# A change to a kernel

A Trainium2 kernel in raw Bass. Each change is traced through the code before it is run; then its result is given, and at the end why.

## The inputs

From the reference program:

~~~python
D_MODEL = 1024
BATCH = 1
SEQ = 2048
DEPTH = 1
DEC_BATCH = 8
DEC_SEQ = 1
PAST_LEN = 4096
PAGE_SIZE = 128
GLA_HEADS = 4
GLA_DV = D_MODEL // 2 // GLA_HEADS
GLA_DK = GLA_DV // 2
GLA_WIDTH = GLA_HEADS * GLA_DV
GLA_KWIDTH = GLA_HEADS * GLA_DK
GLA_RANK = 16
GLA_TAU = 16.0
GLA_CHUNK = 64
SWA_HEADS = 8
SWA_HD = 64
SWA_KV_HEADS = 2
SWA_GROUP = SWA_HEADS // SWA_KV_HEADS
SWA_WIDTH = SWA_HEADS * SWA_HD
SWA_KVWIDTH = SWA_KV_HEADS * SWA_HD
WINDOW = 128
MIX_WIDTH = GLA_WIDTH + SWA_WIDTH
EPS = 1e-6
NEG_INF = -1e30
SPLITS = (GLA_KWIDTH, GLA_KWIDTH, GLA_WIDTH, GLA_WIDTH, GLA_RANK,
          SWA_WIDTH, SWA_KVWIDTH, SWA_KVWIDTH, SWA_WIDTH)
IN_WIDTH = sum(SPLITS)
SPLIT_POINTS = [int(o) for o in np.cumsum(SPLITS)[:-1]]
kernel_name = "hymba_gla_swa_sink_step"
_drawn_inputs = setup_inputs
def setup_inputs(seed: int = 0) -> dict:
    key = jax.random.key(seed)
    ks = jax.random.split(key, 16)
    w_buf = min(WINDOW, PAST_LEN)
    f32 = jnp.float32
    return {
        "x_prompt": jax.random.normal(ks[0], (BATCH, SEQ, D_MODEL), f32),
        "x_sample": jax.random.normal(ks[1], (DEC_BATCH, DEC_SEQ, D_MODEL), f32),
        "state_gla": 0.5 * jax.random.normal(ks[2], (DEPTH, DEC_BATCH, GLA_HEADS, GLA_DK, GLA_DV), f32),
        "cache_win_k": jax.random.normal(ks[3], (DEPTH, DEC_BATCH, w_buf, SWA_KV_HEADS, SWA_HD), f32),
        "cache_win_v": jax.random.normal(ks[4], (DEPTH, DEC_BATCH, w_buf, SWA_KV_HEADS, SWA_HD), f32),
        "norm_in": 1.0 + 0.01 * jax.random.normal(ks[5], (DEPTH, D_MODEL), f32),
        "w_in": jax.random.normal(ks[6], (DEPTH, D_MODEL, IN_WIDTH), f32) * D_MODEL ** -0.5,
        "w_gate_up": jax.random.normal(ks[7], (DEPTH, GLA_RANK, GLA_KWIDTH), f32) * GLA_RANK ** -0.5,
        "b_gate": 0.1 * jax.random.normal(ks[8], (DEPTH, GLA_KWIDTH), f32),
        "gla_norm": 1.0 + 0.01 * jax.random.normal(ks[9], (DEPTH, GLA_DV), f32),
        "attn_sinks": 0.5 * jax.random.normal(ks[10], (DEPTH, SWA_HEADS), f32),
        "w_out": jax.random.normal(ks[11], (DEPTH, MIX_WIDTH, D_MODEL), f32) * MIX_WIDTH ** -0.5,
        "norm_f": 1.0 + 0.01 * jax.random.normal(ks[12], (D_MODEL,), f32),
    }
def setup_inputs(seed=0):
    import zlib
    import numpy as np
    out = dict(_drawn_inputs(seed))
    spreads = {}
    factors = {'norm_in': 3.645, 'gla_norm': 40.334, 'attn_sinks': 64.0, 'norm_f': 33.31}
    for name, (base, spread) in spreads.items():
        noise = np.random.default_rng([zlib.crc32(name.encode()), seed]).standard_normal(out[name].shape)
        drawn = base * np.exp(spread * noise) if base else spread * noise
        out[name] = __import__('jax').numpy.asarray(drawn.astype(out[name].dtype))
    for name, factor in factors.items():
        out[name] = (out[name] * factor).astype(out[name].dtype)
    return out
~~~

## The kernel

This version passes the check below. Parts that the changes do not touch are left out, as marked.

~~~python
from contextlib import ExitStack
import concourse.bass as bass
from concourse import mybir
F32 = mybir.dt.float32
F16 = mybir.dt.float16
BF16 = mybir.dt.bfloat16
I32 = mybir.dt.int32
ALU = mybir.AluOpType
ACT = mybir.ActivationFunctionType
AX = mybir.AxisListType
P = 128
D = 1024
DT = D // P
# ... lines 14 to 18 left out
HG, DK, DV = 4, 64, 128
FT = HG * DK // P
KVH, GRP, HD = 2, 4, 64
RANK = 16
GROUPS = [("gqk", 512), ("sq", 512), ("sklow", 272), ("gv", 512), ("gg", 512), ("sg", 512)]
COL = {}
_c = 0
for _name, _n in GROUPS:
    COL[_name] = _c
    _c += _n
IN_W = _c
OUT_GROUPS = 2
NG = len(GROUPS) + OUT_GROUPS
# ... lines 32 to 38 stand in the diff
P_TOP = float(2 ** 14)
V_UNIT = float(2.0 ** -15)
SCORE_FLOOR = float(2.0 ** -60)
# ... lines 42 to 48 stand in the diff
    def __init__(self, off, j=None):
        self.off, self.j = off, j
        self.p = off % 2
    @property
    def n(self):
        return self.off if self.j is None else self.j * 2 + self.off
    def __add__(self, d):
        return Tile(self.off + d, self.j)
    @property
    def static(self):
        return self.j is None
    @property
    def tokens(self):
        return NS if self.static and self.off == NT else P
    @property
    def sample(self):
        return self.static and self.off == NT
class Events:
    def __init__(self, sem, names):
        self.sem, self.names = sem, names
# ... lines 69 to 73 left out
class Ring:
    def __init__(self, banks, full, freed, order, tail=None, head=None, last=None):
        self.banks, self.full, self.freed, self.order = banks, full, freed, order
# ... lines 77 to 87 left out
    def bank(self, name, t):
        if self._in_head(t):
            return self.banks[self.head.index((name, t.off)) % 2]
        return self.banks[(len(self.order) * t.p + self._index(name, t)) % 2]
# ... lines 92 to 96 left out
    def wait_freed(self, eng, name, t):
# ... lines 98 to 102 left out
        total = sum(1 for _, w in self.order if w == who)
# ... lines 104 to 117 left out
def bcast(ap, axis, n):
    ap = ap.unsqueeze(axis)
    shape = list(ap.shape)
    shape[axis] = n
    return ap.broadcast_to(shape)
def hymba_step_kernel(nc, xT_d, xq_d, xsT_d, xs_d, w_d, gin_d, gout_d, wgu_d, bg_d, sink_d, normf_d, normfT_d,
                      state_d, kcT_d, vc_d, sinks_s_d, ident_d, tri_d, lvl_d, leafscan_d, band_d, older_d, window_d,
                      y_d, ys_d, Sp_d, kp_d, vp_d, Ss_d, ksT_d, vs_d):
    with ExitStack() as ctx:
        def sb(name, shape, dt=F32):
            return ctx.enter_context(nc.sbuf_tensor(name, shape, dt))
        def sem(name):
            return ctx.enter_context(nc.semaphore(name))
# ... lines 131 to 135 left out
        xT = sb("xT", [P, DT, P])
# ... lines 137 to 141 left out
        gv = sb("gla_v", [P, 2, HG * DV])
# ... lines 143 to 149 left out
        vsc = sb("win_v_unscale", [P, 1])
# ... lines 151 to 174 left out
        lsum = sb("decay_sum_leaf", [P, FT, P])
        ogT_hi = sb("ogT_hi", [P, DT, P], F16)
        ogT_lo = sb("ogT_lo", [P, DT, P], F16)
        junk = sb("junk", [P, D], BF16)
        glT = sb("g_lowT", [RANK, P])
        ident = sb("ident", [P, P])
# ... lines 181 to 185 left out
        lvlmask = sb("level_mask", [P, 4, DK])
        leafscan = sb("leaf_scan", [P, 2, P])
        diag = sb("rstd_diag", [P, P])
        gin = sb("norm_in", [P, DT])
        gout = sb("gla_norm", [P, DT])
        wgu = sb("w_gate_up", [RANK, HG * DK])
# ... lines 192 to 200 stand in the diff
        ones = sb("ones", [P, 1])
        xst = sb("x_stat", [P, 2, 8])
        ost = sb("o_stat", [P, 8, HG])
# ... lines 204 to 208 left out
        banks = [ctx.enter_context(nc.psum_tensor(f"bank{i}", [P, 512], F32)) for i in range(8)]
        accS, accG = banks[6], banks[7]
        const_in = sem("const_in")
        w_in_sem = [sem(f"w_staged_{i}") for i in range(4)]
        xT_in = sem("xT_in")
        xq_in = sem("xq_in")
# ... lines 215 to 222 stand in the diff
        w_hi_done = sem("w_hi_done")
        w_lo_done = sem("w_lo_done")
        first_in = sem("first_in")
# ... lines 226 to 228 left out
        pj = Ring(banks[0:2], sem("proj_full"), {"act": sem("proj_freed_act"), "dve": sem("proj_freed_dve")},
                  [("bc", "dve"), ("gqk", "act"), ("sq", "dve"), ("sklow", "dve"), ("gv", "dve"),
                   ("gg", "act"), ("sg", "act")],
                  [("bc", "dve"), ("gqk", "act"), ("sq", "act"), ("sklow", "dve"), ("gv", "dve"), ("low", "act"),
# ... lines 233 to 240 stand in the diff
                        ("y0", "dve"), ("y1", "dve")])
        tr = Ring(banks[4:6], sem("turn_full"), {"act": sem("turn_freed_act"), "dve": sem("turn_freed_dve")},
# ... lines 243 to 250 left out
        act_u = Events(sem("act_norm"), ["ssq", "ln", "exp", "hi"])
        dve_u = Events(sem("dve_norm"), ["ms", "n0", "n1", "rstd", "diag", "lo"])
# ... lines 253 to 255 left out
        pool_w = Events(sem("pool_win"), ["gs"])
# ... lines 257 to 267 left out
        dve_o = Events(sem("dve_out"), ["sg", "amw", "oms", "on0", "on1", "orstd", "gg", "am", "amc", "rsc", "gsc0",
# ... lines 269 to 314 left out
        def w_slice(g, w_in, w_out):
            if g < len(GROUPS):
                return w_in[:, :, COL[GROUPS[g][0]]:COL[GROUPS[g][0]] + GROUPS[g][1]]
            c = (g - len(GROUPS)) * D // OUT_GROUPS
            return w_out[:, :, c:c + D // OUT_GROUPS]
        def group_width(g):
# ... lines 321 to 326 stand in the diff
            s = LEVELS[l]
            b = bsum[:, :, :].rearrange("p f (b c) -> p (f b) c", c=2 * s)
            o = EX[:, l].rearrange("p f (b c) -> p (f b) c", c=2 * s)
            mid = b[:, :, s - 1:s].broadcast_to([P, FT * P // (2 * s), s])
# ... lines 331 to 337 left out
        def _(sp):
            def load_x(t):
                n = t.tokens
                if not (t.static and t.off < 1):
                    dve_u.wait(sp, "lo", t + -1)
                if t.sample:
                    sp.dma_start(xT[:, :, 0:n], xsT_d).then_inc(xT_in, 16)
# ... lines 345 to 349 left out
                src = xs_d if t.sample else xq_d[bass.ds(t.n, 1)].rearrange("a p c -> (a p) c")
                sp.dma_start(xq[0:n, :], src).then_inc(xq_in, 16)
            def load_w(i):
# ... lines 353 to 356 left out
                if before:
                    sp.wait_ge(w_hi_done, 2 * (before[-1] + 1))
# ... lines 359 to 367 left out
            for dst, src in ((gout[:, :], gout_d), (wgu[:, :], wgu_d), (bg[:, :], bg_d), (sink[:, :], sink_d), (normf[:, :], normf_d),
# ... lines 369 to 372 left out
                sp.dma_start(dst, src).then_inc(const_in, 16)
            for i in range(4, NG):
                load_w(i)
            sp.wait_ge(w_lo_done, NG)
# ... lines 377 to 404 left out
            for h in range(HG):
                r, f = DK * (h % 2), h // 2
                sp.dma_start(Sp_d[h], S_bd[r:r + DK, f, h % 2, :]).then_inc(tail_out, 16)
# ... lines 408 to 419 left out
        def _(pe):
# ... lines 421 to 427 left out
            def bc(t):
                n = t.tokens
                pj.wait_free(pe, "bc", t)
                dve_u.wait(pe, "diag", t)
                nc.tensor.matmul(pj.bank("bc", t)[:, 0:n], ones[0:n, :].broadcast_to([n, P]), diag[0:n, 0:n],
                                 start=True, stop=True).then_inc(pj.full, 1)
            def features(t, bank, at_, c0, ntile, step=P):
                n = t.tokens
                for f in range(ntile):
                    c = c0 + f * P
                    mm = split_product(bank[:, at_ + f * step:at_ + f * step + n],
                                       [(w_hi[:, d, c:c + P], w_lo[:, d, c:c + P],
                                         u_hi[:, t.p, d, 0:n], u_lo[:, t.p, d, 0:n]) for d in range(DT)])
                return mm
            def rows(t, bank, at_, c0, width, d0=0, d1=DT):
                n = t.tokens
                return split_product(bank[0:n, at_:at_ + width],
                                     [(u_hi[:, t.p, d, 0:n], u_lo[:, t.p, d, 0:n],
                                       w_hi[:, d, c0:c0 + width], w_lo[:, d, c0:c0 + width]) for d in range(d0, d1)],
                                     start=d0 == 0, stop=d1 == DT)
            def proj_rest(t, name, d0, d1=DT):
# ... lines 449 to 459 stand in the diff
                pj.wait_free(pe, name, t)
# ... lines 461 to 479 stand in the diff
                    mm.then_inc(pj.full, 1)
            def scores(t, pair):
# ... lines 482 to 484 left out
                if pair == 0:
                    pj.wait_freed(pe, "sq", t)
                    pj.wait_freed(pe, "sklow", t)
# ... lines 488 to 506 left out
            def values(t, u):
                if u == 0:
                    if t.static and t.off == 0:
                        pe.wait_ge(z_taken, 1)
                    else:
                        dve_o.wait(pe, "sg", t + -1)
# ... lines 513 to 523 left out
            def turn_low(t):
                tr.wait_free(pe, "glT", t)
                pj.wait_freed(pe, "sklow", t + 1)
# ... lines 527 to 682 left out
            def s_out_proj():
                bank = s_begin("y")
                after(pe, "dve_lo")
                for k in range(DT):
                    c = k * P
                    mm = split_product(bank[:, k * NS:k * NS + NS],
                                       [(wo_hi[:, f, c:c + P], wo_lo[:, f, c:c + P], s_ogh[:, f, :], s_ogl[:, f, :])
# ... lines 690 to 716 stand in the diff
                if not early:
                    proj(nxt, "gqk")
                    scores(t, 0)
                    proj(nxt, "sq")
# ... lines 721 to 727 stand in the diff
                values(t, 1)
# ... lines 729 to 738 stand in the diff
                level_scores(t, "L1", 0)
                values(t, 3)
# ... lines 741 to 755 stand in the diff
                proj_rest(nxt, "sg", 5)
                out_proj(t, 0)
                if not (t.static and t.off + 2 > NT):
                    bc(t + 2)
# ... lines 760 to 762 left out
            proj(S, "gqk")
# ... lines 764 to 803 left out
        def _(act):
# ... lines 805 to 814 left out
            def split_u(t):
                n = t.tokens
                pj.wait_freed(act, "bc", t)
                if not (t.static and t.off < 2):
                    pj.wait_full(act, "sg", t + -2)
                nc.scalar.copy(u_hi[:, t.p, :, 0:n], xT[:, :, 0:n]).then_inc(act_u.sem, 1)
            def take_qk(t):
# ... lines 822 to 825 left out
                nc.scalar.activation(gk[:, t.p, :, 0:n], bank[:, 2:4, 0:n], ACT.Identity,
                                     scale=inv[:, 0:1]).then_inc(pj.freed["act"], 1)
            def take_sq(t):
                n = t.tokens
                pj.wait_full(act, "sq", t)
                bank = pj.bank("sq", t)[:, :].rearrange("p (f c) -> p f c", f=4)
                if t.sample:
                    nc.scalar.activation(s_q[:, :, 0:n], bank[:, :, 0:n], ACT.Identity,
                                         scale=invq[:, 1:2]).then_inc(pj.freed["act"], 1)
                else:
                    nc.scalar.activation(q16[:, t.p, 0], bank, ACT.Identity, scale=V_UNIT).then_inc(act_q.sem, 1)
            def take_gate(t, g):
                n, name = t.tokens, ("gg", "sg")[g]
                pj.wait_full(act, name, t)
                if g == 0 and not (t.static and t.off == 0):
                    tr.wait_full(act, "og1", t + -1)
                nc.scalar.activation(gates[0:n, g * 512:g * 512 + 512], pj.bank(name, t)[0:n, :], ACT.Silu,
                                     scale=inv[0:n, 4 + g:5 + g]).then_inc(pj.freed["act"], 1)
# ... lines 844 to 846 left out
            def first_take_low():
                act.wait_ge(low_turned, 1)
                nc.scalar.copy(glT[:, :], accS[0:RANK, 0:P]).then_inc(low_taken, 1)
# ... lines 850 to 859 left out
            def decays(t):
# ... lines 861 to 865 left out
                nc.scalar.activation(EX[:, S_LEAFQ], EX[:, S_LEAFQ], ACT.Exp, scale=1 / TAU).then_inc(act_g.sem, 1)
                pool_g.wait(act, "D", t)
                dve_g.wait(act, "D", t)
                nc.scalar.activation(EX[:, 0:5], EX[:, 0:5], ACT.Exp, scale=1 / TAU).then_inc(act_g.sem, 1)
# ... lines 870 to 876 left out
            def probs_hi(t, u):
                tr.wait_full(act, f"pt{u}", t)
                if u >= 2:
                    pe_pv.wait(act, f"pv{u - 2}", t)
                elif not (t.static and t.off == 0):
                    pe_pv.wait(act, f"pv{u + 2}", t + -1)
                nc.scalar.activation(PT[:, u % 2, 0, 0], tr.bank(f"pt{u}", t)[:, 0:2 * P].rearrange(
                    "p (h c) -> p h c", h=2), ACT.Identity, scale=P_TOP).then_inc(act_p.sem, 1)
# ... lines 885 to 887 left out
            def take_kst(t):
                tr.wait_full(act, "KST", t)
                nc.scalar.copy(KST[:, :], tr.bank("KST", t)[:, 0:2 * P]).then_inc(tr.freed["act"], 1)
            def head_norm(t):
                n = t.tokens
                pe_o.wait(act, "o", t)
                for h in range(HG):
                    sq_ = nc.scalar.activation(junk[0:n, h * DV:h * DV + DV], accG[0:n, h * DV:h * DV + DV], ACT.Square,
                                               accum_out=ost[0:n, 0, h:h + 1])
# ... lines 897 to 900 left out
                nc.scalar.activation(ost[0:n, 3, :], ost[0:n, 2, :], ACT.Exp, scale=-0.5).then_inc(act_o.sem, 1)
            def take_out(t, g):
# ... lines 903 to 905 left out
                nc.scalar.copy(ogT_hi[:, 4 * g:4 * g + 4, 0:n], bank[:, :, 0:n]).then_inc(act_o.sem, 1)
            def final_norm(t):
                n = t.tokens
                at_ring.wait_freed(act, "y1", t)
                nc.scalar.activation(junk[0:n, :], xres[0:n, :], ACT.Square, accum_out=hst[0:n, 0:1]
                                     ).then_inc(act_o.sem, 1)
                dve_o.wait(act, "hms", t)
# ... lines 913 to 938 stand in the diff
            def s_low():
                pj.wait_full(act, "low", S)
                nc.scalar.copy(glT[:, 0:NS], pj.bank("low", S)[0:RANK, 0:NS]).then_inc(pj.freed["act"], 1)
            def s_take_gates():
                pj.wait_full(act, "gates", S)
                bank = pj.bank("gates", S)[:, 0:DT * NS].rearrange("p (d b) -> p d b", d=DT)
                nc.scalar.activation(s_gates[:, 0:4], bank[:, 0:4], ACT.Silu, scale=inv[:, 4:5])
                nc.scalar.activation(s_gates[:, 4:8], bank[:, 4:8], ACT.Silu, scale=inv[:, 5:6]
                                     ).then_inc(pj.freed["act"], 1)
# ... lines 948 to 963 left out
            def s_rsqrt(x, ln, out, ready, names):
# ... lines 965 to 967 left out
                s_step(out, ln, ACT.Exp, scale=-0.5)
            for dst, src in ((ident[:, :], ident_d), (gin[:, :], gin_d)):
                act.dma_start(dst, src).then_inc(first_in, 16)
# ... lines 971 to 997 stand in the diff
                if early:
                    log_gate(t)
                else:
                    take_qk(nxt)
                probs(t, 0)
# ... lines 1003 to 1017 stand in the diff
                probs(t, 3)
# ... lines 1019 to 1024 stand in the diff
                    square_rows(t + 2)
                head_norm(t)
                log_gate(nxt)
# ... lines 1028 to 1031 left out
                take_gate(nxt, 0)
# ... lines 1033 to 1064 left out
        def _(dve):
            V = nc.vector
            def rsqrt_step(ev, names, a, y0, tmp, y, t, gain=1.0):
                V.tensor_tensor(tmp, y0, y0, ALU.mult).then_inc(ev.sem, 1)
                ev.wait(dve, names[0], t)
                V.scalar_tensor_tensor(out=tmp, in0=tmp, scalar=-0.5 * gain, in1=a, op0=ALU.mult,
                                       op1=ALU.mult).then_inc(ev.sem, 1)
                ev.wait(dve, names[1], t)
                V.scalar_tensor_tensor(out=y, in0=tmp, scalar=1.5 * gain, in1=y0, op0=ALU.add,
                                       op1=ALU.mult).then_inc(ev.sem, 1)
                ev.wait(dve, names[2], t)
            def mean_square(t):
                s = xst[0:t.tokens, t.p]
                act_u.wait(dve, "ssq", t)
                V.tensor_scalar(s[:, 1:2], s[:, 0:1], 1.0 / D, EPS, ALU.mult, ALU.add).then_inc(dve_u.sem, 1)
# ... lines 1080 to 1086 stand in the diff
            def scale_u(t):
# ... lines 1088 to 1095 stand in the diff
                V.tensor_tensor(u_lo[:, t.p, :, 0:n], xT[:, :, 0:n], u_hi[:, t.p, :, 0:n],
                                ALU.subtract).then_inc(dve_u.sem, 1)
            def take_kv(t):
                n = t.tokens
                pj.wait_full(dve, "sklow", t)
                bank = pj.bank("sklow", t)
                if t.sample:
                    V.tensor_scalar(s_knew[:, :], bank[:, 0:n], inv[:, 2:3], None, ALU.mult)
                    V.tensor_scalar(s_vnew, bank[0:n, P:2 * P], inv[0:n, 2:3], None, ALU.mult)
                else:
                    k = k16[:, t.p]
                    V.tensor_scalar(k[:, 0, P:2 * P], bank[:, 0:P], V_UNIT, None, ALU.mult).then_inc(dve_k.sem, 1)
                    V.tensor_scalar(vf[:, t.p, :], bank[:, P:2 * P], V_UNIT, None, ALU.mult)
                    if t.static and t.off == NT - 1:
                        V.tensor_scalar(k_last, bank[:, 0:P], inv[:, 2:3], None, ALU.mult)
                    dve_k.wait(dve, "kh", t)
                    V.scalar_tensor_tensor(out=k[:, 1, P:2 * P], in0=bank[:, 0:P], scalar=V_UNIT,
                                           in1=k[:, 0, P:2 * P], op0=ALU.mult, op1=ALU.subtract)
                V.tensor_scalar(glow[0:n, t.p, :], bank[0:n, 2 * P:2 * P + RANK], inv[0:n, 2:3], None,
                                ALU.mult).then_inc(pj.freed["dve"], 1)
            def split_v(t):
                v = v16[:, t.p]
                pj.wait_freed(dve, "sklow", t)
                V.tensor_copy(v[:, 0], vf[:, t.p])
                V.tensor_tensor(vdiff[:, :], vf[:, 1 - t.p], vf[:, t.p], ALU.subtract).then_inc(dve_v.sem, 1)
                dve_v.wait(dve, "vd", t)
                V.tensor_tensor(v[:, 1], vf[:, t.p], v[:, 0], ALU.subtract)
                V.tensor_copy(v[:, 2], vdiff[:, :]).then_inc(dve_v.sem, 1)
                dve_v.wait(dve, "vh", t)
                V.tensor_tensor(v[:, 3], vdiff[:, :], v[:, 2], ALU.subtract).then_inc(dve_v.sem, 1)
            def take_sq(t):
                act_q.wait(dve, "qh", t)
                V.scalar_tensor_tensor(out=q16[:, t.p, 1], in0=pj.bank("sq", t)[:, :].rearrange(
                    "p (f c) -> p f c", f=GRP), scalar=V_UNIT, in1=q16[:, t.p, 0], op0=ALU.mult, op1=ALU.subtract
                                       ).then_inc(pj.freed["dve"], 1)
            def take_gv(t):
                n = t.tokens
                pj.wait_full(dve, "gv", t)
                V.tensor_scalar(gv[0:n, t.p, :], pj.bank("gv", t)[0:n, :], inv[0:n, 3:4], None,
                                ALU.mult).then_inc(pj.freed["dve"], 1)
            def take_z(t):
# ... lines 1137 to 1140 left out
                z.then_inc(tr.freed["dve"], 1)
# ... lines 1142 to 1264 left out
            def mean_heads(t):
                o = ost[0:t.tokens]
                act_o.wait(dve, "oss", t)
                V.tensor_scalar(o[:, 1, :], o[:, 0, :], 1.0 / DV, EPS, ALU.mult, ALU.add).then_inc(dve_o.sem, 1)
            def gate_gla(t):
# ... lines 1270 to 1273 left out
                pj.wait_freed(dve, "gg", t)
                for h in range(HG):
                    g = gates[0:n, h * DV:h * DV + DV]
                    gg = V.scalar_tensor_tensor(out=g, in0=accG[0:n, h * DV:h * DV + DV], scalar=o[:, 5, h:h + 1],
                                                in1=g, op0=ALU.mult, op1=ALU.mult)
                gg.then_inc(dve_o.sem, 1)
            def scale_rows(t):
                n = t.tokens
                a = amax[0:n]
                dve_o.wait(dve, "gg", t)
# ... lines 1284 to 1296 left out
            def take_out(t, g):
                n = t.tokens
                act_o.wait(dve, f"hi{g}", t)
                bank = tr.bank(f"og{g}", t)[:, :].rearrange("p (f c) -> p f c", f=4)
                V.tensor_tensor(ogT_lo[:, 4 * g:4 * g + 4, 0:n], bank[:, :, 0:n], ogT_hi[:, 4 * g:4 * g + 4, 0:n],
                                ALU.subtract).then_inc(tr.freed["dve"], 1)
            def residual(t, groups=range(OUT_GROUPS)):
# ... lines 1304 to 1306 left out
                for g in groups:
                    at_ring.wait_full(dve, f"y{g}", t)
                    x = xres[0:n, g * 512:g * 512 + 512]
                    V.scalar_tensor_tensor(out=x, in0=at_ring.bank(f"y{g}", t)[0:n, :], scalar=isc[0:n, g:g + 1],
                                           in1=x, op0=ALU.mult, op1=ALU.add).then_inc(at_ring.freed["dve"], 1)
            def final_norm(t):
# ... lines 1313 to 1315 left out
                V.tensor_scalar(h[:, 1:2], h[:, 0:1], 1.0 / D, EPS, ALU.mult, ALU.add).then_inc(dve_o.sem, 1)
                act_o.wait(dve, "hexp", t)
# ... lines 1318 to 1365 stand in the diff
                    lo.then_inc(w_lo_done, 1)
            S = Tile(NT)
            def s_done(ins):
                ins.then_inc(smp["dve"].sem, 1)
            def s_freed(ins):
                ins.then_inc(pj.freed["dve"], 1)
# ... lines 1372 to 1465 left out
            def s_split_out():
                after(dve, "dve_gg")
                pj.wait_freed(dve, "pv", S)
                s_done(V.tensor_reduce(s_am[:, 0, :], s_og.rearrange("p d b -> p b d"), AX.X, ALU.max,
                                       apply_absolute_value=True))
# ... lines 1471 to 1483 left out
            def s_residual():
# ... lines 1485 to 1490 left out
                half = DT // OUT_GROUPS
# ... lines 1492 to 1502 left out
            def s_final_norm():
                after(dve, "act_hexp")
                rsqrt_step(smp["dve"], ["hn0", "hn1", "hr"], s_hn[:, 1, :], s_hn[:, 3, :], s_hn[:, 4, :],
                           s_hn[:, 5, :], Tile(0))
                s_done(V.tensor_tensor(s_y, s_y, bcast(s_hn[:, 5, :], 1, DT), ALU.mult))
                after(dve, "dve_hn")
                s_done(V.tensor_tensor(s_y, s_y, bcast(normfT[:, :], 2, NS), ALU.mult))
            V.memset(ones[:, :], 1.0).then_inc(ones_set, 1)
            V.memset(k16[:, 0, :, 0:P], 0.0)
# ... lines 1512 to 1524 stand in the diff
                    first_take_z()
# ... lines 1526 to 1548 stand in the diff
                    V.tensor_scalar(nsig[:, :], invq[:, 1:2], inv[:, 2:3], -1.0 / (V_UNIT * V_UNIT), ALU.mult, ALU.mult
                                    ).then_inc(scored, 1)
                    dve.wait_ge(scored, 1)
# ... lines 1552 to 1570 stand in the diff
                    row_max(t, 1)
                if not early:
                    take_sq(nxt)
                take_pt(t, 0)
                take_pt(t, 1)
# ... lines 1576 to 1581 stand in the diff
                if not early:
                    take_kv(nxt)
# ... lines 1584 to 1587 left out
                if not early:
# ... lines 1589 to 1681 left out
def _columns():
    import numpy as np
    heads = np.concatenate([np.arange(HD) + HD * (GRP * kv + f) for f in range(GRP) for kv in range(KVH)])
    gq, gk, gv, gg, low, sq, sk, sv, sg = np.split(
        np.arange(IN_W), np.cumsum([256, 256, 512, 512, 16, 512, 128, 128]))
    return [np.concatenate([gq, gk]), sq[heads], np.concatenate([sk, sv, low]), gv, gg, sg[heads]], heads
def kernel(**inputs):
# ... lines 1689 to 1697 left out
    rows = lambda w: w.reshape(DT, P, -1).transpose(1, 0, 2).reshape(P, -1)
    half = D // OUT_GROUPS
# ... lines 1700 to 1760 left out
~~~

## The check

Each version is built for the chip and then run in the instruction-level simulator with its race detector on. The run must end, and the outputs must be finite and agree with the reference within bounds. A version can fail by a data race, a semaphore race, a deadlock, NaN or inf, wrong values, a read of memory that it has not written, or a refusal by the build. The simulator fills memory that was never written with NaN and refuses most reads of bytes that still belong to an earlier tile. The race detector takes semaphore waits and drains, with what follows from them, as order. Queue order serves between TensorE's matmuls and transposes, except in the row-tile case below; on another engine it does not order a compute instruction's write after an earlier compute instruction's read, whatever the distance. It also counts as data races, when nothing orders them, two engines on one PSUM bank and 32-partition quadrant, reads included; two matmuls from different row tiles of one tiling mode into one bank and quadrant; and two Pool instructions in which different Q7 cores both read or both write the same 16 partitions, the cores being counted from each operand's start partition. A wait on an engine's compute instruction covers its earlier compute instructions. Most reads of SBUF or PSUM bytes last written under another tensor's name are refused, padding included.

## Change 1, to the kernel above

~~~diff
--- before.py
+++ after.py
@@ -32,7 +32,7 @@
 LEVELS = (64, 32, 16, 8)
 LEAF = 8
 LEAF_FLOOR = -20.0
-U_SCALE = float(2 ** 10)
+U_TOP = float(2 ** 10)
 W_TOP = float(2 ** 15)
 EXP_ONE = float(2 ** 23)
 O_TOP = float(2 ** 14)
@@ -42,7 +42,6 @@
 LOG_EXP_SET = "natural_log_exp_and_others"
 PREP = [2, 0, 1, 3, 4, 5, 6, 7]
 STAGE_OF = [2, 3, 1, 0, 2, 3, 1, 0]
-SUM_ROWS = 4
 DVE_LEVELS = 2
 S_LEVEL, S_STATE, S_LEAFK, S_INTER, S_LEAFQ = 0, 4, 5, 6, 7
 class Tile:
@@ -192,9 +191,10 @@
         bg = sb("b_gate", [P, FT])
         sink = sb("sinks", [P, 8])
         nsink = sb("neg_sinks", [P, 8])
-        wabs = sb("w_abs", [P, 2, DT])
-        wsq = sb("w_squares", [P, 2, DT])
         wcol = sb("w_col", [P, 4])
+        gcol = sb("gain_col", [P, 4])
+        gsq = sb("gain_squares", [P, DT])
+        ugain = sb("u_gain", [P, DT])
         gs = sb("w_scale", [P, 2, DT])
         inv = sb("inv_scale", [P, NG])
         invq = sb("inv_scale_q", [P, 2])
@@ -215,8 +215,11 @@
         xres_in = sem("xres_in")
         y_out = sem("y_out")
         tail_out = sem("tail_out")
-        w_square_sum = sem("w_square_sum_done")
-        w_row = sem("w_row_bound_done")
+        gain = sem("gain_squares_summed")
+        gain_dve = sem("gain_dve_steps")
+        gain_bound = sem("gain_bound_done")
+        w_gram = sem("w_gram_done")
+        w_row = sem("w_squares_summed")
         w_bound = sem("w_bound_done")
         w_scaled = sem("w_scale_done")
         w_dve = sem("w_dve_steps")
@@ -233,8 +236,8 @@
                    ("gates", "act"), ("z", "dve"), ("kt", "dve"), ("kv0", "dve"), ("kv1", "dve"), ("sc0", "dve"),
                    ("sc1", "dve"), ("kv2", "dve"), ("kv3", "dve"), ("pT", "dve"), ("pv", "dve"), ("o", "dve"),
                    ("ss", "dve"), ("y", "dve"), ("hs", "dve")],
-                  [("bc", 0), ("sklow", 0), ("bc", 1), ("gqk", 0), ("sklow", 1), ("gqk", 1), ("sq", 0), ("sq", 1),
-                   ("gv", 0), ("gv", 1), ("gg", 0), ("sg", 0), ("gg", 1), ("sg", 1)])
+                  [("bc", 0), ("sklow", 0), ("gqk", 0), ("bc", 1), ("sq", 0), ("sklow", 1), ("gv", 0), ("gqk", 1),
+                   ("sq", 1), ("gv", 1), ("gg", 0), ("sg", 0), ("gg", 1), ("sg", 1)])
         at_ring = Ring(banks[2:4], sem("attn_full"), {"act": sem("attn_freed_act"), "dve": sem("attn_freed_dve")},
                        [("s0", "dve"), ("s1", "dve"), ("s2", "dve"), ("s3", "dve"),
                         ("leaf0", "dve"), ("leaf1", "dve"), ("L1", "dve"), ("L2", "dve"),
@@ -321,6 +324,8 @@
             return GROUPS[g][1] if g < len(GROUPS) else D // OUT_GROUPS
         def staged(i):
             return stage[STAGE_OF[i]][:, 0:DT * group_width(PREP[i])].rearrange("p (d c) -> p d c", d=DT)
+        def gram_at(i):
+            return banks[4 + i % 2][:, 0:P]
         def wait_staged(eng, i):
             eng.wait_ge(w_in_sem[STAGE_OF[i]], 16 * (STAGE_OF[:i].count(STAGE_OF[i]) + 1))
         def level_differences(E, l):
@@ -449,11 +454,29 @@
                 mm = rows(t, pj.bank(name, t), 0, COL[name], 512, d0, d1)
                 if d1 == DT:
                     mm.then_inc(pj.full, 1)
+            def gain_sum():
+                pe.wait_ge(gain, 1)
+                nc.tensor.matmul(accG[:, NG:NG + 1], ones[:, :].broadcast_to([P, P]), gcol[:, 0:1],
+                                 start=True, stop=True).then_inc(gain_bound, 1)
+            def gram(i):
+                wait_staged(pe, i)
+                if i >= 2:
+                    pe.wait_ge(w_row, i - 1)
+                n = group_width(PREP[i])
+                top = staged(i).bitcast(BF16).rearrange("p d (c two) -> p d c two", two=2)[:, :, :, 1]
+                out = gram_at(i)
+                blocks = [(c, min(P, n - c)) for c in range(0, n, P)]
+                blocks = blocks[:1] + blocks[:1:-1] + blocks[1:2]
+                for d in range(DT):
+                    for c, w in blocks:
+                        mm = nc.tensor.matmul(out[0:w, 0:w], top[:, d, c:c + w], top[:, d, c:c + w],
+                                              start=d == 0 and c == 0, stop=d == DT - 1 and (c, w) == blocks[-1])
+                mm.then_inc(w_gram, 1)
             def bound(i):
                 pe.wait_ge(w_row, i + 1)
                 nc.tensor.matmul(accG[:, i:i + 1], ones[:, :].broadcast_to([P, P]), wcol[:, 0:1],
                                  start=True, stop=True).then_inc(w_bound, 1)
-            def proj(t, name, d1=DT, halfway=None):
+            def proj(t, name, d1=DT, between={}):
                 if t.static and t.off <= 1:
                     i = PREP.index([g for g, _ in GROUPS].index(name))
                     pe.wait_ge(w_lo_done, i + 1)
@@ -461,19 +484,15 @@
                 dve_u.wait(pe, "lo", t)
                 bank = pj.bank(name, t)
                 if name in ("gqk", "sq"):
-                    mm = features(t, bank, 0, COL[name], 2)
-                    if halfway is not None:
-                        bound(halfway)
-                    mm = features(t, bank, 2 * P, COL[name] + 2 * P, 2)
+                    for f in range(4):
+                        mm = features(t, bank, f * P, COL[name] + f * P, 1)
+                        for step, i in between.get(f, ()):
+                            step(i)
                 elif name == "gates":
                     mm = features(t, bank, 0, COL["gg"], DT, step=NS)
                 elif name == "sklow":
                     features(t, bank, 0, COL[name], 1)
                     mm = rows(t, bank, P, COL[name] + P, P + RANK)
-                elif halfway is not None:
-                    rows(t, bank, 0, COL[name], 512, 0, DT // 2)
-                    bound(halfway)
-                    mm = rows(t, bank, 0, COL[name], 512, DT // 2, DT)
                 else:
                     mm = rows(t, bank, 0, COL[name], 512, 0, d1)
                 if d1 == DT:
@@ -690,27 +709,31 @@
                                         for f in range(DT)])
                 mm.then_inc(pj.full, 1)
             pe.wait_ge(ones_set, 1)
+            gain_sum()
             bc(Tile(0))
+            gram(0)
             bound(0)
+            gram(1)
             bound(1)
             proj(Tile(0), "sklow")
+            gram(2)
+            bound(2)
+            proj(Tile(0), "gqk")
             bc(Tile(1))
-            bound(2)
-            proj(Tile(0), "gqk", halfway=3)
+            gram(3)
+            proj(Tile(0), "sq", between={0: [(bound, 3)], 1: [(gram, 4)], 2: [(bound, 4)]})
             proj(Tile(1), "sklow")
-            proj(Tile(1), "gqk")
-            proj(Tile(0), "sq", halfway=4)
-            proj(Tile(1), "sq")
+            gram(5)
+            proj(Tile(0), "gv", 2)
             bound(5)
-            proj(Tile(0), "gv")
+            proj_rest(Tile(0), "gv", 2)
             first_turn_low()
-            proj(Tile(1), "gv")
-            bound(6)
-            proj(Tile(0), "gg")
+            gram(6)
+            proj(Tile(1), "gqk", between={0: [(bound, 6)], 1: [(gram, 7)], 2: [(bound, 7)]})
             pe.wait_ge(init, 1)
             first_gate_up()
             scores(Tile(0), 0)
-            proj(Tile(0), "sg", halfway=7)
+            proj(Tile(1), "sq")
             def body(t):
                 nxt = t + 1
                 early = t.static and t.off == 0
@@ -721,7 +744,9 @@
                 turn_probs(t, 0)
                 turn_probs(t, 1)
                 scores(t, 1)
-                if not early:
+                if early:
+                    proj(nxt, "gv")
+                else:
                     proj(nxt, "sklow")
                     proj(nxt, "gv", 4)
                 values(t, 0)
@@ -729,10 +754,10 @@
                 turn_probs(t, 2)
                 turn_probs(t, 3)
                 if early:
-                    proj(nxt, "gg", 3)
+                    proj(t, "gg")
                 leaf_scores(t)
                 if early:
-                    proj_rest(nxt, "gg", 3, 6)
+                    proj(t, "sg")
                 else:
                     proj_rest(nxt, "gv", 4)
                 values(t, 2)
@@ -741,15 +766,11 @@
                 level_scores(t, "L2", 2)
                 turn_keys(t)
                 turn_low(t)
-                if early:
-                    proj_rest(nxt, "gg", 6)
-                else:
-                    proj(nxt, "gg", 3)
+                proj(nxt, "gg", 3)
                 gate_up(t)
                 gla_out(t)
                 state_update(t)
-                if not early:
-                    proj_rest(nxt, "gg", 3)
+                proj_rest(nxt, "gg", 3)
                 proj(nxt, "sg", 5)
                 turn_out(t, 0)
                 turn_out(t, 1)
@@ -913,26 +934,18 @@
                 nc.scalar.activation(hst[0:n, 2:3], hst[0:n, 1:2], ACT.Ln).then_inc(act_o.sem, 1)
                 act_o.wait(act, "hln", t)
                 nc.scalar.activation(hst[0:n, 3:4], hst[0:n, 2:3], ACT.Exp, scale=-0.5).then_inc(act_o.sem, 1)
-            def sum_w(i):
-                wait_staged(act, i)
-                if i >= 1:
-                    act.wait_ge(w_square_sum, i)
-                src, n = staged(i), group_width(PREP[i])
-                unread = [w.rearrange("p d c -> p (d c)").bitcast(BF16)[:, 0:n]
-                          for w in (ogT_hi[:, 0:4], ogT_hi[:, 4:8], ogT_lo[:, 0:4], ogT_lo[:, 4:8])]
-                for d in range(SUM_ROWS, DT):
-                    a = nc.scalar.activation(unread[d - SUM_ROWS], src[:, d], ACT.Square,
-                                             accum_out=wabs[:, i % 2, d:d + 1])
-                a.then_inc(w_square_sum, 1)
             def hi_w(i):
                 act.wait_ge(w_scaled, i + 1)
                 if i == len(GROUPS):
                     act.wait_ge(w_lo_done, i - 1)
                 src, hi = staged(i), w_slice(PREP[i], w_hi, wo_hi)
-                for d in range(DT):
-                    h = nc.scalar.activation(hi[:, d], src[:, d], ACT.Identity, scale=gs[:, i % 2, d:d + 1])
-                    if d % 4 == 3:
-                        h.then_inc(w_hi_done, 1)
+                for half in (slice(0, 4), slice(4, DT)):
+                    if PREP[i] < len(GROUPS):
+                        h = nc.scalar.activation(hi[:, half], src[:, half], ACT.Identity, scale=gs[:, i % 2, 0:1])
+                    else:
+                        for d in range(DT)[half]:
+                            h = nc.scalar.activation(hi[:, d], src[:, d], ACT.Identity, scale=gs[:, i % 2, d:d + 1])
+                    h.then_inc(w_hi_done, 1)
             S = Tile(NT)
             def s_step(out, x, fn, **kw):
                 nc.scalar.activation(out, x, fn, **kw).then_inc(smp["act"].sem, 1)
@@ -971,27 +984,21 @@
             nc.scalar.preload_act_table_set(LOG_EXP_SET)
             square_rows(Tile(0))
             norm_rows(Tile(0))
-            sum_w(0)
             split_u(Tile(0))
-            sum_w(1)
             for i in range(NG):
-                if i == 6:
-                    first_take_low()
                 hi_w(i)
-                if i == 1:
-                    split_u(Tile(1))
-                if i + 2 < NG:
-                    sum_w(i + 2)
-                if i == 0:
+                if i == 2:
                     square_rows(Tile(1))
                     norm_rows(Tile(1))
-                if i == 2:
                     take_qk(Tile(0))
+                    split_u(Tile(1))
                 if i == 3:
+                    take_sq(Tile(0))
+                if i == 5:
+                    first_take_low()
+                if i == 6:
                     take_qk(Tile(1))
-                    take_sq(Tile(0))
-                if i == 4:
-                    take_sq(Tile(1))
+            take_sq(Tile(1))
             def body(t):
                 nxt = t + 1
                 early = t.static and t.off == 0
@@ -1003,15 +1010,10 @@
                 probs(t, 1)
                 if early:
                     act.wait_ge(w_lo_done, NG)
-                    probs_hi(t, 0)
-                    probs_hi(t, 1)
-                    take_gate(t, 0)
-                    take_gate(t, 1)
-                    nc.scalar.preload_act_table_set(LOG_EXP_SET)
                 else:
                     take_sq(nxt)
-                    probs_hi(t, 0)
-                    probs_hi(t, 1)
+                probs_hi(t, 0)
+                probs_hi(t, 1)
                 if early:
                     decays(t)
                 probs(t, 2)
@@ -1019,6 +1021,10 @@
                 probs_hi(t, 2)
                 probs_hi(t, 3)
                 sink_term(t)
+                if early:
+                    take_gate(t, 0)
+                    take_gate(t, 1)
+                    nc.scalar.preload_act_table_set(LOG_EXP_SET)
                 take_kst(t)
                 take_low(t)
                 if not (t.static and t.off + 2 > NT):
@@ -1080,7 +1086,7 @@
             def norm_x(t):
                 n, s = t.tokens, xst[0:t.tokens, t.p]
                 act_u.wait(dve, "exp", t)
-                rsqrt_step(dve_u, ["n0", "n1", "rstd"], s[:, 1:2], s[:, 3:4], s[:, 4:5], s[:, 5:6], t, U_SCALE)
+                rsqrt_step(dve_u, ["n0", "n1", "rstd"], s[:, 1:2], s[:, 3:4], s[:, 4:5], s[:, 5:6], t)
                 if not (t.static and t.off == 0):
                     pj.wait_full(dve, "bc", t + -1)
                 V.tensor_scalar(diag[0:n, 0:n], ident[0:n, 0:n], s[:, 5:6], None, ALU.mult).then_inc(dve_u.sem, 1)
@@ -1088,8 +1094,10 @@
                 n = t.tokens
                 dve.wait_ge(xT_in, (t.n + 1) * 16)
                 pj.wait_full(dve, "bc", t)
-                V.tensor_tensor(xT[:, :, 0:n], xT[:, :, 0:n], bcast(pj.bank("bc", t)[:, 0:n], 1, DT),
-                                ALU.mult).then_inc(pj.freed["dve"], 1)
+                for d in range(DT):
+                    u = V.scalar_tensor_tensor(out=xT[:, d, 0:n], in0=xT[:, d, 0:n], scalar=ugain[:, d:d + 1],
+                                               in1=pj.bank("bc", t)[:, 0:n], op0=ALU.mult, op1=ALU.mult)
+                u.then_inc(pj.freed["dve"], 1)
             def split_u(t):
                 n = t.tokens
                 act_u.wait(dve, "hi", t)
@@ -1318,48 +1326,54 @@
                 rsqrt_step(dve_o, ["hn0", "hn1", "hr"], h[:, 1:2], h[:, 3:4], h[:, 4:5], h[:, 5:6], t)
                 V.scalar_tensor_tensor(out=xres[0:n, :], in0=xres[0:n, :], scalar=h[:, 5:6], in1=normf[0:n, :],
                                        op0=ALU.mult, op1=ALU.mult).then_inc(dve_o.sem, 1)
-            def w_gain(g):
-                return (gin if g < len(GROUPS) else gout)[:, :]
-            def row_bound(i):
-                s, m, n = i % 2, SUM_ROWS, group_width(PREP[i])
+            def gain_squares():
+                V.tensor_tensor(gsq[:, :], gin[:, :], gin[:, :], ALU.mult).then_inc(gain_dve, 1)
+                dve.wait_ge(gain_dve, 1)
+                V.tensor_reduce(gcol[:, 0:1], gsq[:, :], AX.X, ALU.add).then_inc(gain, 1)
+            def power_steps(total, col, done, n0):
+                half_exp, unscale, scale = (col[:, k:k + 1].bitcast(I32) for k in (1, 2, 3))
+                V.tensor_scalar(half_exp, total.bitcast(I32), 24, None, ALU.logical_shift_right).then_inc(done, 1)
+                dve.wait_ge(done, n0 + 1)
+                V.tensor_scalar(scale, half_exp, -EXP_ONE, 189 * EXP_ONE, ALU.mult, ALU.add)
+                V.tensor_scalar(unscale, half_exp, EXP_ONE, 65 * EXP_ONE, ALU.mult, ALU.add).then_inc(done, 1)
+                dve.wait_ge(done, n0 + 2)
+            def gain_scale():
+                dve.wait_ge(gain_bound, 1)
+                power_steps(accG[:, NG:NG + 1], gcol, gain_dve, 1)
+                V.tensor_scalar(ugain[:, :], gin[:, :], gcol[:, 3:4], U_TOP, ALU.mult, ALU.mult).then_inc(gain_dve, 1)
+                dve.wait_ge(gain_dve, 4)
+            def square_sum(i):
                 if i >= 1:
-                    dve.wait_ge(w_scaled, i)
-                wait_staged(dve, i)
-                V.tensor_reduce(wabs[:, s, 0:SUM_ROWS], staged(i)[:, 0:SUM_ROWS], AX.X, ALU.max,
-                                apply_absolute_value=True).then_inc(w_dve, 1)
-                dve.wait_ge(w_dve, 5 * i + 1)
-                dve.wait_ge(w_square_sum, i + 1)
-                V.tensor_tensor(wabs[:, s, :], wabs[:, s, :], w_gain(PREP[i]), ALU.mult).then_inc(w_dve, 1)
-                dve.wait_ge(w_dve, 5 * i + 2)
-                V.scalar_tensor_tensor(out=wsq[:, s, 0:m], in0=wabs[:, s, 0:m], scalar=float(n), in1=wabs[:, s, 0:m],
-                                       op0=ALU.mult, op1=ALU.mult)
-                V.tensor_tensor(wsq[:, s, m:DT], wabs[:, s, m:DT], w_gain(PREP[i])[:, m:DT], ALU.mult
-                                ).then_inc(w_dve, 1)
-                dve.wait_ge(w_dve, 5 * i + 3)
-                V.tensor_reduce(wcol[:, 0:1], wsq[:, s, :], AX.X, ALU.add).then_inc(w_row, 1)
+                    dve.wait_ge(w_row, i)
+                    dve.wait_ge(w_bound, i)
+                dve.wait_ge(w_gram, i + 1)
+                V.tensor_tensor_reduce(lsum[:, 0, :], gram_at(i), ident[:, :], 1.0, 0.0, ALU.mult, ALU.add,
+                                       wcol[:, 0:1]).then_inc(w_row, 1)
             def scale_w(i):
                 g = PREP[i]
                 dve.wait_ge(w_bound, i + 1)
-                half_exp, unscale, scale = (wcol[:, k:k + 1].bitcast(I32) for k in (1, 2, 3))
-                V.tensor_scalar(half_exp, accG[:, i:i + 1].bitcast(I32), 24, None, ALU.logical_shift_right
-                                ).then_inc(w_dve, 1)
-                dve.wait_ge(w_dve, 5 * i + 4)
-                V.tensor_scalar(scale, half_exp, -EXP_ONE, 189 * EXP_ONE, ALU.mult, ALU.add)
-                V.tensor_scalar(unscale, half_exp, EXP_ONE, 65 * EXP_ONE, ALU.mult, ALU.add).then_inc(w_dve, 1)
-                dve.wait_ge(w_dve, 5 * i + 5)
-                V.tensor_scalar(gs[:, i % 2, :], w_gain(g), wcol[:, 3:4], W_TOP, ALU.mult, ALU.mult
-                                ).then_inc(w_scaled, 1)
-                c = 1.0 / W_TOP / (U_SCALE if g < len(GROUPS) else 1.0)
-                V.tensor_scalar(inv[:, g:g + 1], wcol[:, 2:3], c, None, ALU.mult)
-                if g == 2:
-                    V.tensor_scalar(vsc[:, :], wcol[:, 2:3], c / (V_UNIT * P_TOP), None, ALU.mult)
-                if g < 2:
-                    V.tensor_scalar(invq[:, g:g + 1], wcol[:, 2:3], c * DK ** -0.5, None, ALU.mult)
+                power_steps(accG[:, i:i + 1], wcol, w_dve, 2 * i)
+                if g < len(GROUPS):
+                    V.tensor_scalar(gs[:, i % 2, 0:1], wcol[:, 3:4], W_TOP, None, ALU.mult).then_inc(w_scaled, 1)
+                    c, unit = 1.0 / W_TOP / U_TOP, gcol[:, 2:3]
+                    V.tensor_scalar(inv[:, g:g + 1], wcol[:, 2:3], c, unit, ALU.mult, ALU.mult)
+                    if g == 2:
+                        V.tensor_scalar(vsc[:, :], wcol[:, 2:3], c / (V_UNIT * P_TOP), unit, ALU.mult, ALU.mult)
+                    if g < 2:
+                        V.tensor_scalar(invq[:, g:g + 1], wcol[:, 2:3], c * DK ** -0.5, unit, ALU.mult, ALU.mult)
+                else:
+                    V.tensor_scalar(gs[:, i % 2, :], gout[:, :], wcol[:, 3:4], W_TOP, ALU.mult, ALU.mult
+                                    ).then_inc(w_scaled, 1)
+                    V.tensor_scalar(inv[:, g:g + 1], wcol[:, 2:3], 1.0 / W_TOP, None, ALU.mult)
             def lo_w(i, half):
                 dve.wait_ge(w_hi_done, 2 * i + half + 1)
-                for d in (range(4), range(4, DT))[half]:
+                rows = [slice(d, d + 1) for d in range(4 * half, 4 * half + 4)]
+                if PREP[i] < len(GROUPS):
+                    rows = [slice(4 * half, 4 * half + 4)]
+                for d in rows:
+                    k = d.start if len(rows) > 1 else 0
                     lo = V.scalar_tensor_tensor(out=w_slice(PREP[i], w_lo, wo_lo)[:, d], in0=staged(i)[:, d],
-                                                scalar=gs[:, i % 2, d:d + 1],
+                                                scalar=gs[:, i % 2, k:k + 1],
                                                 in1=w_slice(PREP[i], w_hi, wo_hi)[:, d],
                                                 op0=ALU.mult, op1=ALU.subtract)
                 if half:
@@ -1512,13 +1526,15 @@
             V.memset(vf[:, 1, :], 0.0)
             V.memset(S_bd[:, :, :, :], 0.0)
             dve.wait_ge(first_in, 16 * 2)
+            gain_squares()
+            gain_scale()
             mean_square(Tile(0))
             norm_x(Tile(0))
             scale_u(Tile(0))
-            row_bound(0)
+            square_sum(0)
+            scale_w(0)
             split_u(Tile(0))
-            scale_w(0)
-            row_bound(1)
+            square_sum(1)
             for i in range(NG):
                 if i == NG - 1:
                     dve.wait_ge(w_lo_done, i)
@@ -1526,23 +1542,30 @@
                     row_max(Tile(0), 0)
                     row_max(Tile(0), 1)
                 lo_w(i, 0)
-                if i + 1 < NG:
-                    scale_w(i + 1)
-                lo_w(i, 1)
                 if i == 0:
+                    scale_w(1)
+                if i == 2:
+                    lo_w(2, 1)
                     mean_square(Tile(1))
                     norm_x(Tile(1))
+                    scale_u(Tile(1))
+                if 1 <= i < NG - 1:
+                    square_sum(i + 1)
+                    scale_w(i + 1)
+                if i == 2:
+                    split_u(Tile(1))
+                else:
+                    lo_w(i, 1)
                 if i == 1:
-                    split_u(Tile(1))
-                if i == 2:
+                    take_kv(Tile(0))
+                    split_v(Tile(0))
+                if i == 3:
+                    take_sq(Tile(0))
+                if i == 4:
                     take_kv(Tile(1))
                     split_v(Tile(1))
-                if i + 2 < NG:
-                    row_bound(i + 2)
-                if i == 0:
-                    take_kv(Tile(0))
-                    split_v(Tile(0))
-                    scale_u(Tile(1))
+                if i == 5:
+                    take_gv(Tile(0))
                 if i == 3:
                     dve.wait_ge(const_in, 16 * 13)
                     V.tensor_copy(older16[:, :], window[:, :])
@@ -1552,19 +1575,13 @@
                     V.tensor_scalar(nsig[:, :], nsig[:, :], -SCORE_FLOOR, None, ALU.min)
                     V.tensor_scalar(s_sink[:, 1:2], s_sink[:, 0:1], -1.0, None, ALU.mult)
                     V.tensor_scalar(nsink[:, :], sink[:, :], -1.0, None, ALU.mult).then_inc(init, 1)
-                if i == 3:
-                    take_sq(Tile(0))
-                if i == 4:
-                    take_sq(Tile(1))
-                    take_gv(Tile(0))
-                if i == 5:
-                    take_gv(Tile(1))
             dve.wait_ge(w_lo_done, NG)
             V.memset(QE, 0.0).then_inc(init, 1)
             def body(t):
                 nxt = t + 1
                 early = t.static and t.off == 0
                 if early:
+                    take_sq(nxt)
                     sums(t)
                 else:
                     row_max(t, 0)
@@ -1576,6 +1593,7 @@
                 row_max(t, 2)
                 row_max(t, 3)
                 if early:
+                    take_gv(nxt)
                     dve.wait_ge(init, 2)
                     factors(t)
                 take_pt(t, 2)
~~~

### Trace

1. The hunks, in order.
- `U_SCALE` becomes `U_TOP`; `SUM_ROWS` goes.
- `wabs` and `wsq` go; `gcol`, `gsq`, `ugain` come (128 bytes out, 80 in per partition).
- `w_square_sum` goes; `gain`, `gain_dve`, `gain_bound`, `w_gram` come.
- The `pj` head order is permuted. `gram_at` takes banks 4 and 5.
- PE: `gain_sum`, `gram`, `between`, new prologue and first-body order.
- ACT: `sum_w` goes; `hi_w` works by halves; `split_u`, `take_*` and the gates move.
- DVE: `scale_u` applies `ugain`; `square_sum`, `power_steps`, `gain_scale`, `lo_w` by halves, new loop order.

2. Gain chain. `gain_squares` takes `gain_dve` to 1 and waits 1; the reduce raises `gain`. `gain_sum` waits for that and writes `accG[:, 8:9]`. `power_steps(..., 1)` waits 2 and 3, then `ugain` gives 4 and `dve.wait_ge(gain_dve, 4)`. Could `bound(0)` write bank 7 during the DVE read of it? It waits `w_row` 1, raised by `square_sum(0)`, which is issued after that read was waited on. Columns 0 to 7 and 8 do not overlap. Closed.

3. `gram`. For n=272 the blocks become (0,128), (256,16), (128,128); for n=512 they are 0, 384, 256, 128. Only d=0, c=0 has `start`, and it covers 128x128, so later writes add on set bits, as the Trainium skill's PSUM page states; the last is full and carries `stop`. All contract over 128 partitions, so no second row tile appears. Operands are bf16 at 2 bytes past a word, step 2: element-aligned, legal. The diagonal sums squares of truncated weights.

4. Does a gram bank get overwritten while DVE reads it? `gram(i)` waits `w_row >= i-1`, so `square_sum(i-2)` is done with bank 4+i%2. `bound(7)` waits `w_row` 8 before the PE goes on to its body, so the turning ring finds both banks drained.

5. `square_sum` has one PSUM and one SBUF input, which VectorE may take. Its `lsum[:, 0, :]` is scratch; the next write waits `w_row` i. `wcol[:, 0:1]` is rewritten only after `w_bound` i, so the PE read is over. Before the body's `sums`, `scale_w(7)` has waited `w_bound` 8, hence `w_row` 8.

6. `scale_w`: `w_dve` grows by 2 per trip; waits 1,2 at i=0, 7,8 at i=3, 15,16 at i=7. The unsignalled readers of `wcol[:, 2:3]` lie before the next `half_exp`, whose awaited increment covers them. For `gs[:, i % 2]`, `scale_w(3)` follows `lo_w(2, 0)`, which waits `w_hi_done` 5, so `hi_w(1)` is over; the awaited `w_dve` covers `lo_w(1, 1)`. `scale_w(7)` likewise follows `lo_w(6, 0)`.

7. Staging waits left ACT and DVE with `sum_w` and `row_bound`. Only `gram` calls `wait_staged` in the printed code; DVE sees it through `w_gram`, ACT through `w_scaled`. A reload waits `w_hi_done`, which follows `w_scaled`, `w_bound` and the gram, so the PE's read is over. `hi_w` raises two counts per trip, `lo_w` expects 2i+1 and 2i+2.

8. Ring order. PE issues bc0, sklow0, gqk0, bc1, sq0, sklow1, gv0, gqk1, sq1, gv1, gg0, sg0, gg1, sg1: the new head exactly, 14 entries. DVE frees bc0, sklow0, bc1, sq0, sklow1, gv0, sq1, gv1; ACT gqk0, gqk1, gg0, sg0, gg1, sg1. Both follow the head. `proj(.., "gv", 2)` signals only in `proj_rest`; with `between` the last `mm` is f=3.

9. Deadlock, first trips. `square_sum(2)` at i=1 needs `gram(2)`, behind sklow0, which needs `w_lo_done` 1 from i=0. gqk0 needs 2, from `lo_w(1, 1)` after `bound(2)`: met. bc1 needs `diag(1)`; DVE reaches `norm_x(1)` after `lo_w(2, 1)`, ACT `norm_rows(1)` after `hi_w(2)`: met.

10. Middle. Does `scale_w(3)` wait on a projection that waits on DVE? `bound(3)` is inside sq0, which needs `w_lo_done` 3; `lo_w(2, 1)` was moved ahead, so it holds. ACT frees gqk0 before its `split_u(1)`, and that needs only `scale_u(1)`. `bound(4)` needs `square_sum(4)`, in turn `gram(4)`, issued at f=1. gv0 waits for `take_sq(0)` at DVE i=3, and `bound(5)` for `square_sum(5)` at i=4: met.

11. Last. `gram(6)` follows gv0; its `bound(6)` is in gqk1, whose bank sklow1 was freed at i=4. `bound(7)` needs `square_sum(7)`, after `lo_w(6, 0)` and `hi_w(6)`; ACT stands past `first_take_low`, which needs only the PE's earlier turn. DVE at i=7 needs `first_gate_up` and `scores(Tile(0), 0)`, both after gqk1. sq1 needs gv0 freed at i=5. The bodies of `first_turn_low`, `first_gate_up` and `first_take_z` are left out; their visible dependencies are satisfied.

12. First body. gv1 needs gqk1 freed, gg0 needs `take_sq(nxt)`, sg0 needs `take_gv(nxt)`; DVE issues both before `factors`. ACT takes gg0 and sg0 after `probs_hi(t, 3)`, whose turns the PE issued before gg0. gg1 needs gg0 freed and sg1 needs sg0: no cycle.

13. Scales. `half_exp` makes `scale` times the root of the total lie in about [0.5, 1). So u is at most 32 × 1024 = 32768 and an input weight about 2^15, truncation adding under one percent: both fit fp16. `U_TOP` and `unit` are undone in `inv`, `vsc` and `invq`; out groups omit both. Sample columns use the same `scale_u`.

14. Out groups: does the gain outside the bound overflow fp16? `gla_norm` is about 40. A half of `w_out` has squared norm near 512, truncated slightly below, so scale is 2^-5 or 2^-6; a weight's deviation is at most about 32, times 41 and five deviations gives about 7000, below 65504. Small queries: typical `q16` is near 0.5, so hi plus lo still has ample bits.

15. `scale_u` in eight pieces signals on the last, which covers the others; the ACT copy waits on `freed`. `lo_w` indices: k stays 0 for input groups, d for out groups, matching `gs` as written.

16. No fault is found. The riskiest new access is the shared reuse of banks 4 and 5 and `wcol`, closed by `pe.wait_ge(w_row, i - 1)` and `dve.wait_ge(w_bound, i)`. Residual doubt lies in left-out helpers and the builder's acceptance of `tensor_tensor_reduce`. The forecast is a pass.

Verdict before the run: it passes the check (chance of passing: 82 in 100).

### Result

The version passed the check. It also gave the right result on a Trainium2 chip.

## Why change 1 passed

A near version failed with a data race:

~~~text
PsumBankConflict: PSUM bank conflict (core 0): PE WRITE(bank7) and the earlier DVE READ(bank7) both use PSUM bank 7, partitions 0-31, and nothing orders them: the earlier instruction is DVE instruction #26 and engine PE is only synchronized with DVE instructions through #25.
Prior Instruction I-11350 : DVE TensorScalarPtr wait:S[w_bound_done]>=1 out=[dt.int32@w_col_set+1:[[4, 128], [1, 1]]] in=[dt.int32@bank7_set:[[512, 128], [1, 1]], 24] op0=AluOpType.logical_shift_right reverse0=False op1=AluOpType.bypass reverse1=False apply_transpose=False is_tensor_scalar_addr=False is_scalar_tensor_tensor=False is_tensor_tensor_scan=False negate_second_output=False  update:S[w_dve_steps]++1
[cut]
~~~

From that version to this one:

~~~diff
--- before.py
+++ after.py
@@ -326,5 +326,5 @@
             return stage[STAGE_OF[i]][:, 0:DT * group_width(PREP[i])].rearrange("p (d c) -> p d c", d=DT)
         def gram_at(i):
-            return accG[:, P * (1 + i % 3):P * (2 + i % 3)]
+            return banks[4 + i % 2][:, 0:P]
         def wait_staged(eng, i):
             eng.wait_ge(w_in_sem[STAGE_OF[i]], 16 * (STAGE_OF[:i].count(STAGE_OF[i]) + 1))
@@ -461,6 +461,6 @@
             def gram(i):
                 wait_staged(pe, i)
-                if i >= 3:
-                    pe.wait_ge(w_row, i - 2)
+                if i >= 2:
+                    pe.wait_ge(w_row, i - 1)
                 n = group_width(PREP[i])
                 top = staged(i).bitcast(BF16).rearrange("p d (c two) -> p d c two", two=2)[:, :, :, 1]
@@ -991,7 +991,7 @@
                     square_rows(Tile(1))
                     norm_rows(Tile(1))
+                    take_qk(Tile(0))
                     split_u(Tile(1))
-                    take_qk(Tile(0))
-                if i == 4:
+                if i == 3:
                     take_sq(Tile(0))
                 if i == 5:
@@ -1560,6 +1560,7 @@
                     take_kv(Tile(0))
                     split_v(Tile(0))
+                if i == 3:
+                    take_sq(Tile(0))
                 if i == 4:
-                    take_sq(Tile(0))
                     take_kv(Tile(1))
                     split_v(Tile(1))
~~~

The place most easily broken is bank 7. `power_steps(accG[:, i:i + 1], wcol, w_dve, 2 * i)` reads it on VectorE just after `bound(i)` fills it, while TensorE runs on to the next gram.

In the near version `gram_at` returned a slice of `accG`. DVE #26 waits for `w_bound` 1 and shifts by 24, so it is the first step of `scale_w(0)`. The cut message does not name the PE write; it is likely `gram(1)`, which wrote `accG` columns 256 to 383 with no `w_row` wait, since 1 is below 3. TensorE was synchronized through #25, likely `square_sum(0)` by way of `bound(0)`. Disjoint columns do not help. The check and the Trainium skill's PSUM page both count by bank and 32-partition quadrant.

`return banks[4 + i % 2][:, 0:P]` takes the gram out of bank 7. The next bank 7 write is then `bound(1)`, behind `pe.wait_ge(w_row, i + 1)`, here 2. `square_sum(1)` raises that after the `scale_w(0)` read, and a wait on an engine's compute instruction covers its earlier compute instructions.

Within banks 4 and 5, `pe.wait_ge(w_row, i - 1)` makes `gram(i)` wait until `square_sum(i - 2)` has read the same bank. Its neighbour uses the other bank.

The trace in hindsight. The forecast was right. Step 4 decided it for banks 4 and 5. Step 2 closed bank 7 only for the gain read against `bound(0)`; no step closed the `scale_w(i)` read against the next `bound`, the kind of read that the near run caught.

Step 13 is false: "root of the total lie in about [0.5, 1)". With `half_exp` h, `scale` is 2^(62-h) and the root runs from 2^(h-63.5) to 2^(h-62.5), so the product lies between about 0.354 and 0.707. For `norm_in`, root 116.6 over 256 is about 0.456. The no-overflow finding survives.

The `first_*` helpers in step 11 rested on left-out lines. The pass settles that doubt and step 16's doubt over `tensor_tensor_reduce`.

To carry over. When scratch matmuls are added beside a PSUM tile that VectorE reads, order every TensorE write against that read by bank and quadrant, since disjoint columns give no protection.
